# Index-score operands prefetched during the layer-1 projection: feature-tile order, projection staging width, and a held key, query and weight buffer set

A Trainium2 kernel in raw Bass, reviewed for correctness before it was run.

## The reference

~~~python
import math
import jax, jax.numpy as jnp
from jax import lax
import numpy as np
D_MODEL = 1024
BATCH = 1
SEQ = 2048
DEPTH = 2
CHUNK = 64
MEM_LEN = 256
HEAD_DIM = 64
EPS = 1e-6
A_HEADS = 8
A_KV_HEADS = 2
A_WINDOW = 128
A_WIN_CHUNKS = A_WINDOW // CHUNK
B_HEADS = 8
SB_BLOCK = 128
C_HEADS = 16
C_KV_LATENT = 256
IDX_HEADS = 8
IDX_DIM = 64
C_TOPK_MAX = 256
C_BLOCK = 128
M_HEADS = 4
A_W = A_HEADS * HEAD_DIM
A_KVW = A_KV_HEADS * HEAD_DIM
B_W = B_HEADS * HEAD_DIM
C_W = C_HEADS * HEAD_DIM
M_W = M_HEADS * HEAD_DIM
EVEN_SPLITS = (A_W, A_KVW, A_KVW, A_W, B_W, B_W, B_W, B_W, M_W, M_W)
EVEN_IN = sum(EVEN_SPLITS)
EVEN_OUT = A_W + B_W + M_W
ODD_SPLITS = (C_W, C_KV_LATENT, IDX_HEADS * IDX_DIM, IDX_DIM, IDX_HEADS, C_W, M_W, M_W)
ODD_IN = sum(ODD_SPLITS)
ODD_OUT = C_W + M_W
N_EVEN = (DEPTH + 1) // 2
N_ODD = DEPTH // 2
kernel_name = 'hybrid_swa_stickbreak_dsa_memory_trunk'
def rmsnorm(x, g):
    xf = x.astype(jnp.float32)
    y = xf * lax.rsqrt(jnp.mean(xf * xf, axis=-1, keepdims=True) + EPS)
    return (y * g.astype(jnp.float32)).astype(x.dtype)
def alibi_slopes(n):
    return 2.0 ** (-8.0 * jnp.arange(1, n + 1, dtype=jnp.float32) / n)
def split_cols(t, sizes):
    out, off = [], 0
    for s in sizes:
        out.append(t[..., off:off + s])
        off += s
    return out
def sliding_window_sink_attention(q, k, v, sinks):
    B, S = q.shape[:2]
    nc = S // CHUNK
    g = A_HEADS // A_KV_HEADS
    W = A_WIN_CHUNKS * CHUNK
    qc = q.reshape(B, nc, CHUNK, A_KV_HEADS, g, HEAD_DIM)
    kc = k.reshape(B, nc, CHUNK, A_KV_HEADS, HEAD_DIM)
    vc = v.reshape(B, nc, CHUNK, A_KV_HEADS, HEAD_DIM)
    pad = ((0, 0), (A_WIN_CHUNKS - 1, 0), (0, 0), (0, 0), (0, 0))
    kp, vp = jnp.pad(kc, pad), jnp.pad(vc, pad)
    kb = jnp.concatenate([kp[:, i:i + nc] for i in range(A_WIN_CHUNKS)], axis=2)
    vb = jnp.concatenate([vp[:, i:i + nc] for i in range(A_WIN_CHUNKS)], axis=2)
    s = jnp.einsum('bcqhgd,bckhd->bchgqk', qc, kb).astype(jnp.float32) * (HEAD_DIM ** -0.5)
    cidx = jnp.arange(nc)[:, None]
    qpos = cidx * CHUNK + jnp.arange(CHUNK)[None, :]
    kpos = (cidx - (A_WIN_CHUNKS - 1)) * CHUNK + jnp.arange(W)[None, :]
    dist = jnp.abs(qpos[:, :, None] - kpos[:, None, :]).astype(jnp.float32)
    slopes = alibi_slopes(A_HEADS).reshape(A_KV_HEADS, g)
    s = s - slopes[None, None, :, :, None, None] * dist[None, :, None, None, :, :]
    valid = (kpos >= 0)[None, :, None, None, None, :]
    s = jnp.where(valid, s, -jnp.inf)
    sink = jnp.broadcast_to(sinks.astype(jnp.float32).reshape(A_KV_HEADS, g)[None, None, :, :, None, None],
                            s.shape[:-1] + (1,))
    p = jax.nn.softmax(jnp.concatenate([s, sink], axis=-1), axis=-1)[..., :-1]
    o = jnp.einsum('bchgqk,bckhd->bcqhgd', p.astype(v.dtype), vb)
    return o.reshape(B, S, A_W)
def stick_breaking_attention(q, k, v):
    B, S = q.shape[:2]
    scale = HEAD_DIM ** -0.5
    outs = []
    for blk in range(S // SB_BLOCK):
        q0 = blk * SB_BLOCK
        L = q0 + SB_BLOCK
        z = jnp.einsum('bqhd,bkhd->bhqk', q[:, q0:L], k[:, :L]).astype(jnp.float32) * scale
        tpos = q0 + jnp.arange(SB_BLOCK)
        causal = jnp.arange(L)[None, :] < tpos[:, None]
        log_keep = jnp.where(causal, jax.nn.log_sigmoid(-z), 0.0)
        suffix = lax.cumsum(log_keep, axis=3, reverse=True) - log_keep
        a = jnp.where(causal, jnp.exp(jax.nn.log_sigmoid(z) + suffix), 0.0)
        outs.append(jnp.einsum('bhqk,bkhd->bqhd', a.astype(v.dtype), v[:, :L]))
    return jnp.concatenate(outs, axis=1).reshape(B, S, B_W)
def dsa_sparse_attention(q, c_kv, w_uk, w_uv, q_idx, k_idx, w_idx):
    B, S = q.shape[:2]
    top_k = min(C_TOPK_MAX, S // 4)
    slopes = alibi_slopes(C_HEADS)
    spos = jnp.arange(S)
    bidx = jnp.arange(B)[:, None, None]
    idx_scale = (IDX_DIM ** -0.5) * (IDX_HEADS ** -0.5)
    def block(i):
        q0 = i * C_BLOCK
        qb = lax.dynamic_slice_in_dim(q, q0, C_BLOCK, axis=1)
        qib = lax.dynamic_slice_in_dim(q_idx, q0, C_BLOCK, axis=1)
        wib = lax.dynamic_slice_in_dim(w_idx, q0, C_BLOCK, axis=1)
        tpos = q0 + jnp.arange(C_BLOCK)
        admissible = (spos[None, :] // CHUNK) <= (tpos[:, None] // CHUNK)
        isc = jax.nn.relu(jnp.einsum('bqhd,bsd->bqhs', qib, k_idx).astype(jnp.float32))
        isc = jnp.einsum('bqh,bqhs->bqs', wib.astype(jnp.float32), isc) * idx_scale
        isc = jnp.where(admissible[None], isc, -jnp.inf)
        top_val, top_idx = lax.top_k(isc, top_k)
        sel_ok = jnp.isfinite(top_val)
        c_sel = c_kv[bidx, top_idx]
        q_lat = jnp.einsum('bqhd,lhd->bqhl', qb, w_uk)
        s = jnp.einsum('bqhl,bqkl->bqhk', q_lat, c_sel).astype(jnp.float32) * (HEAD_DIM ** -0.5)
        dist = jnp.abs(tpos[None, :, None] - top_idx).astype(jnp.float32)
        s = s - slopes[None, None, :, None] * dist[:, :, None, :]
        s = jnp.where(sel_ok[:, :, None, :], s, -jnp.inf)
        p = jax.nn.softmax(s, axis=-1)
        o_lat = jnp.einsum('bqhk,bqkl->bqhl', p.astype(c_sel.dtype), c_sel)
        return jnp.einsum('bqhl,lhd->bqhd', o_lat, w_uv)
    o = lax.map(block, jnp.arange(S // C_BLOCK))
    return jnp.transpose(o, (1, 0, 2, 3, 4)).reshape(B, S, C_W)
def memory_attention(q, mem_n, w_mem_kv):
    B, M = mem_n.shape[:2]
    mk, mv = split_cols(mem_n @ w_mem_kv, (M_W, M_W))
    mk = mk.reshape(B, M, M_HEADS, HEAD_DIM)
    mv = mv.reshape(B, M, M_HEADS, HEAD_DIM)
    s = jnp.einsum('bshd,bmhd->bhsm', q, mk).astype(jnp.float32) * (HEAD_DIM ** -0.5)
    p = jax.nn.softmax(s, axis=-1)
    o = jnp.einsum('bhsm,bmhd->bshd', p.astype(mv.dtype), mv)
    return o.reshape(q.shape[0], q.shape[1], M_W)
def even_layer(x, mem, norm_g, w_in, sinks, mem_norm_g, w_mem_kv, w_out):
    B, S, _ = x.shape
    h = rmsnorm(x, norm_g)
    qa, ka, va, ga, qb, kb, vb, gb, qm, gm = split_cols(h @ w_in, EVEN_SPLITS)
    oa = sliding_window_sink_attention(qa.reshape(B, S, A_HEADS, HEAD_DIM),
                                       ka.reshape(B, S, A_KV_HEADS, HEAD_DIM),
                                       va.reshape(B, S, A_KV_HEADS, HEAD_DIM), sinks)
    ob = stick_breaking_attention(qb.reshape(B, S, B_HEADS, HEAD_DIM),
                                  kb.reshape(B, S, B_HEADS, HEAD_DIM),
                                  vb.reshape(B, S, B_HEADS, HEAD_DIM))
    om = memory_attention(qm.reshape(B, S, M_HEADS, HEAD_DIM), rmsnorm(mem, mem_norm_g), w_mem_kv)
    y = jnp.concatenate([oa * jax.nn.silu(ga), ob * jax.nn.silu(gb), om * jax.nn.silu(gm)], axis=-1)
    return x + y @ w_out
def odd_layer(x, mem, norm_g, w_in, kv_norm_g, w_uk, w_uv, mem_norm_g, w_mem_kv, w_out):
    B, S, _ = x.shape
    h = rmsnorm(x, norm_g)
    qc, ckv, qi, ki, wi, gc, qm, gm = split_cols(h @ w_in, ODD_SPLITS)
    ckv = rmsnorm(ckv, kv_norm_g)
    oc = dsa_sparse_attention(qc.reshape(B, S, C_HEADS, HEAD_DIM), ckv, w_uk, w_uv,
                              qi.reshape(B, S, IDX_HEADS, IDX_DIM), ki, wi)
    om = memory_attention(qm.reshape(B, S, M_HEADS, HEAD_DIM), rmsnorm(mem, mem_norm_g), w_mem_kv)
    y = jnp.concatenate([oc * jax.nn.silu(gc), om * jax.nn.silu(gm)], axis=-1)
    return x + y @ w_out
def setup_inputs(seed: int = 0) -> dict:
    key = jax.random.key(seed)
    ks = jax.random.split(key, 20)
    def nrm(k, shape, scale):
        return jax.random.normal(k, shape, jnp.float32) * scale
    return {
        'x': nrm(ks[0], (BATCH, SEQ, D_MODEL), 1.0),
        'mem': nrm(ks[1], (BATCH, MEM_LEN, D_MODEL), 1.0),
        'e_norm': 1.0 + nrm(ks[2], (N_EVEN, D_MODEL), 0.02),
        'e_w_in': nrm(ks[3], (N_EVEN, D_MODEL, EVEN_IN), D_MODEL ** -0.5),
        'e_sinks': nrm(ks[4], (N_EVEN, A_HEADS), 0.5),
        'e_mem_norm': 1.0 + nrm(ks[5], (N_EVEN, D_MODEL), 0.02),
        'e_w_mem_kv': nrm(ks[6], (N_EVEN, D_MODEL, 2 * M_W), D_MODEL ** -0.5),
        'e_w_out': nrm(ks[7], (N_EVEN, EVEN_OUT, D_MODEL), EVEN_OUT ** -0.5),
        'o_norm': 1.0 + nrm(ks[8], (N_ODD, D_MODEL), 0.02),
        'o_w_in': nrm(ks[9], (N_ODD, D_MODEL, ODD_IN), D_MODEL ** -0.5),
        'o_kv_norm': 1.0 + nrm(ks[10], (N_ODD, C_KV_LATENT), 0.02),
        'o_w_uk': nrm(ks[11], (N_ODD, C_KV_LATENT, C_HEADS, HEAD_DIM), C_KV_LATENT ** -0.5),
        'o_w_uv': nrm(ks[12], (N_ODD, C_KV_LATENT, C_HEADS, HEAD_DIM), C_KV_LATENT ** -0.5),
        'o_mem_norm': 1.0 + nrm(ks[13], (N_ODD, D_MODEL), 0.02),
        'o_w_mem_kv': nrm(ks[14], (N_ODD, D_MODEL, 2 * M_W), D_MODEL ** -0.5),
        'o_w_out': nrm(ks[15], (N_ODD, ODD_OUT, D_MODEL), ODD_OUT ** -0.5),
        'final_norm': 1.0 + nrm(ks[16], (D_MODEL,), 0.02),
    }
def reference(x, mem, e_norm, e_w_in, e_sinks, e_mem_norm, e_w_mem_kv, e_w_out,
              o_norm, o_w_in, o_kv_norm, o_w_uk, o_w_uv, o_mem_norm, o_w_mem_kv, o_w_out,
              final_norm):
    h = x
    for layer in range(DEPTH):
        i = layer // 2
        if layer % 2 == 0:
            h = even_layer(h, mem, e_norm[i], e_w_in[i], e_sinks[i], e_mem_norm[i],
                           e_w_mem_kv[i], e_w_out[i])
        else:
            h = odd_layer(h, mem, o_norm[i], o_w_in[i], o_kv_norm[i], o_w_uk[i], o_w_uv[i],
                          o_mem_norm[i], o_w_mem_kv[i], o_w_out[i])
    return rmsnorm(h, final_norm)
_drawn_inputs = setup_inputs
def setup_inputs(seed=0):
    import zlib
    import numpy as np
    out = dict(_drawn_inputs(seed))
    spreads = {}
    factors = {'e_sinks': 3.945,
     'e_mem_norm': 5.96,
     'o_kv_norm': 8.0,
     'o_mem_norm': 8.0,
     'final_norm': 2.862}
    for name, (base, spread) in spreads.items():
        noise = np.random.default_rng([zlib.crc32(name.encode()), seed]).standard_normal(out[name].shape)
        drawn = base * np.exp(spread * noise) if base else spread * noise
        out[name] = __import__('jax').numpy.asarray(drawn.astype(out[name].dtype))
    for name, factor in factors.items():
        out[name] = (out[name] * factor).astype(out[name].dtype)
    return out
~~~

## The kernel before

This version passed the check below.

Parts that the change does not touch are left out, as marked.

~~~python
from contextlib import ExitStack
import concourse.bass as bass
from concourse import mybir
F32 = mybir.dt.float32
BF16 = mybir.dt.bfloat16
F32R = mybir.dt.float32r
I32 = mybir.dt.int32
U32 = mybir.dt.uint32
U8 = mybir.dt.uint8
ALU = mybir.AluOpType
ACT = mybir.ActivationFunctionType
AX_X = mybir.AxisListType.X
P = 128
S = 2048
D = 1024
NT = S // P
HD = 64
EPS = 1e-6
MEM = 256
TOPK = 256
LAT = 256
A_HEADS, B_HEADS, C_HEADS, I_HEADS, M_HEADS = 8, 8, 16, 8, 4
SCALE = HD ** -0.5
IDX_SCALE = (HD ** -0.5) * (I_HEADS ** -0.5)
MASKED = -1.0e30
NEVER = -3.0e38
YW = 1280
BANK = 512
SIGN = 0x80000000
PIECE = 1024
PB = PIECE // P
GB = BANK // P
FM0 = {"qa": 0, "ka": 4, "qb": 5, "kb": 9, "qm": 13}
FM1 = {"qi": 0, "ki": 4, "qc": 5, "qm": 13}
NFM = 15
HT = S // 2
def slopes(n):
    return [2.0 ** (-8.0 * h / n) for h in range(1, n + 1)]
def chunks(n, w):
    return [(a, min(w, n - a)) for a in range(0, n, w)]
class Scope:
    made = 0
    def __init__(self, nc):
        self.nc = nc
        self.ctx = ExitStack()
        Scope.made += 1
# ... lines 47 to 50 left out
    def __exit__(self, *e):
# ... lines 52 to 61 left out
        self.ctx.close()
    def close(self):
        self.__exit__(None, None, None)
    def sb(self, name, shape, dt=F32, side=None):
        return self.ctx.enter_context(self.nc.sbuf_tensor(self.tag + name, shape, dt, side=side))
    def ps(self, name, shape, dt=F32):
        return self.ctx.enter_context(self.nc.psum_tensor(self.tag + name, shape, dt))
    def sem(self, name):
        self.taken.append(self.ctx.enter_context(self.nc.semaphore(self.tag + name)))
# ... lines 71 to 157 left out
    elif n // 2 == 1:
        for k in range(2):
            body(0, k)
    if n % 2:
        body(n // 2, 0)
def split_matmuls(nc, out, sta, mov, last):
    n = len(sta)
    for j, ((sh, sl), (mh, ml)) in enumerate(zip(sta, mov)):
        nc.tensor.matmul(out, sh, mh, start=(j == 0), stop=False)
        nc.tensor.matmul(out, sh, ml, start=False, stop=False)
        ins = nc.tensor.matmul(out, sl, mh, start=False, stop=(j == n - 1))
    ins.then_inc(last, 1)
def project(nc, srcT, KT, T, w_fm, nfm, fm_scale, fm_out, tm_jobs, WW=2 * P, beside=None, fetch=(), fetched_from=0):
    gw = min(BANK, T)
    ng = T // gw
    nt = T // P
    TG = 2
    fetch_parts = (T - fetched_from) // gw if fetch else 0
    widths = [sum(width for _, _, width, _ in job) for job in tm_jobs]
    pieces_by = [16 * sum(len(job) for job in tm_jobs[:n + 1]) for n in range(len(tm_jobs))]
    seg = T // len(srcT[0])
    def tokens(j, t0, n):
        return tuple(part[t0 // seg][:, j, t0 % seg:t0 % seg + n] for part in srcT)
    with Scope(nc) as sc:
        raw = sc.sb("w", [P, KT, WW])
        w = [raw[:, :, k * P:(k + 1) * P] for k in range(2)]
        wh = [sc.sb(f"wh{k}", [P, KT, WW], F32R) for k in range(2)]
        wl = [sc.sb(f"wl{k}", [P, KT, WW], F32R) for k in range(2)]
        parts = [sc.sb(f"parts{k}", [P, 2, gw], F32R) for k in range(4)]
        scale = sc.sb("scale", [P, 2])
        ready = sc.sb("ready", [P, 1])
        gate = sc.sb("gate", [P, 1])
        rows = [t[:].bitcast(F32) for t in parts]
        acc = [sc.ps(f"acc{k}", [P, BANK]) for k in range(4)]
        w_in = sc.sems("w_in", 2)
        wide_in = sc.sem("wide_in")
        set_up = sc.sem("set_up")
# ... lines 195 to 206 left out
        with nc.Block() as block:
            @block.sync
            def _(sp):
                sp.sem_inc(w_split, 2)
                def step(i, k):
                    sp.wait_ge(w_split, i * 2 + k + 1)
                    sp.dma_start(w[k], w_fm[bass.ds(i * 2 + k, 1), :, :, :]
                                 .rearrange("a p k m -> p (a k) m")).then_inc(w_in[k], 16)
                if fetch:
                    for n in range(2):
# ... lines 217 to 220 left out
                            sp.dma_start(t[:, :, part], d[:, :, part]).then_inc(fetched[a], 16)
                    for n in range(2, nfm):
                        step(n // 2, n % 2)
                else:
                    in_pairs(sp, nfm, step)
                for n, job in enumerate(tm_jobs):
                    x0 = 0
                    sp.wait_ge(w_split, nfm + n + 2)
                    for wd, _, width, _ in job:
                        sp.dma_start(raw[:, :, x0:x0 + width], wd.rearrange("(k p) n -> p k n", p=P)
                                     ).then_inc(wide_in, 16)
                        x0 += width
            def low_parts(i, k):
                for g in range(ng):
                    nc.gpsimd.wait_ge(raw_made, (i * 2 + k) * ng + g + 5)
                    b = (k * ng + g) % 4
                    nc.gpsimd.tensor_tensor(parts[b][:, 1, :], parts[b][:, 1, :].bitcast(F32),
                                            parts[b][:, 0, :].bitcast(F32), ALU.subtract).then_inc(lo_made, 1)
            def weights(eng, ops, low_parts):
                eng.sem_inc(used, 2)
                ops.memset(ready[:], 0.0).then_inc(set_up, 1)
                eng.wait_ge(set_up, 1)
                def split(m, k, src, arrived, count, width):
                    eng.wait_ge(used, m + 1)
                    eng.wait_ge(arrived, count)
                    ops.tensor_tensor(gate[:], ready[:], ready[:], ALU.add)
                    ops.tensor_copy(wh[k][:, :, 0:width], src).then_inc(w_hi, 1)
                    eng.wait_ge(w_hi, m + 1)
                    ops.tensor_tensor(wl[k][:, :, 0:width], src,
# ... lines 250 to 278 left out
            def _(pe):
                pe.sem_inc(raw_made, 4)
                pe.sem_inc(rowed, 4)
                def step(i, k):
                    pe.wait_ge(w_split, i * 2 + k + 3)
                    for g in range(ng):
                        r = (i * 2 + k) * ng + g
                        bank = (k * ng + g) % 4
                        if fetch and g * gw >= fetched_from:
                            pe.wait_ge(fetched[(g * gw - fetched_from) // gw], 16 * len(fetch))
                        pe.wait_ge(raw_made, r + 1)
                        split_matmuls(nc, acc[bank][:, 0:gw],
# ... lines 291 to 296 left out
                for n, width in enumerate(widths):
                    m = nfm + n
                    pe.wait_ge(w_split, m + 3)
                    for t in range(nt):
# ... lines 301 to 304 left out
                        split_matmuls(nc, acc[r % 4][:, 0:width], [tokens(j, t * P, P) for j in range(KT)],
                                      [(wh[m % 2][:, j, 0:width], wl[m % 2][:, j, 0:width]) for j in range(KT)],
                                      summed)
                    pe.wait_ge(summed, ng * nfm + (n + 1) * nt)
                    pe.sem_inc(used, 1)
            @block.scalar
            def _(act):
                for k in range(4):
                    act.sem_inc(stored[k], 16)
                def store(i, k, g):
# ... lines 315 to 317 left out
                    act.dma_start(fm_out[:, bass.ds((i * 2 + k) * P, P), g * gw:(g + 1) * gw].rearrange(
                        "n p t -> p n t"), parts[b][:].bitcast(F32)).then_inc(stored[b], 16)
                def step(i, k):
                    nc.scalar.copy(scale[:, k:k + 1], fm_scale[:, bass.ds(i * 2 + k, 1)]).then_inc(scale_set, 1)
                    act.wait_ge(scale_set, i * 2 + k + 1)
                    for g in range(ng):
                        b = (k * ng + g) % 4
                        act.wait_ge(stored[b], (i * 32 + k * 16 + 16) if ng == 4 else (i * 16 + 16))
                        act.wait_ge(summed, (i * 2 + k) * ng + g + 1)
                        nc.scalar.mul(parts[b][:, 0, :], acc[b][:, 0:gw], scale[:, k:k + 1])
# ... lines 328 to 334 left out
                for k in range(4):
                    act.wait_ge(stored[k], 16 * (fm_uses[k] + 1))
                sent = [0] * 4
                for n, job in enumerate(tm_jobs):
                    for t in range(nt):
                        r = n * nt + t
                        q = r // TG
                        if r % TG == 0 and sent[q % 4]:
                            act.wait_ge(rows_out[q % 4], sent[q % 4])
                        act.wait_ge(summed, ng * nfm + r + 1)
                        x0 = 0
                        for _, _, width, silu in job:
# ... lines 347 to 361 left out
def project_halves(nc, hT, late_dram, w_fm, nfm, fm_scale, fm_out, jobs_of, beside, between, ramp):
    KT, WW, TG = D // P, 2 * P, 2
# ... lines 364 to 368 left out
    NU, NE = 2 * per, 2 * per_half
# ... lines 370 to 389 left out
    with Scope(nc) as sc:
# ... lines 391 to 415 left out
        with nc.Block() as block:
            @block.sync
            def _(sp):
                def load(u):
                    half, n, of_rows = unit(u)
                    k = place[u][1]
                    if of_rows:
                        sp.wait_ge(w_split, u)
                        x0 = 0
                        for wd, _, w, _ in jobs[half][n - nfm]:
                            sp.dma_start(raw[:, :, x0:x0 + w], wd.rearrange("(k p) n -> p k n", p=P)
                                         ).then_inc(w_in[k], 16)
                            x0 += w
                    else:
# ... lines 430 to 544 left out
def latent_products(nc, c, ckv, gain, w_keys, w_values, kc, vc, search, keys):
    KT, CH, NP, NF, NV = LAT // P, 4, NT // 2, 8, 4
    NE = CH * (NF + NV * CH)
    per = NF + NV * CH
    TG, NR = 2, 5
# ... lines 550 to 821 left out
def first_norms(nc, c, x, mem, gains, w_keys, w_values, km, vm, hT):
    KT, MT, NX, R, TPB, MH = D // P, MEM // P, NT, 8, 3, MEM
    NP = MT + NX // 2
    NI, NU = 2 * NP, 4
    FIRST = 6
    with Scope(nc) as sc:
# ... lines 828 to 874 left out
        with nc.Block() as block:
            @block.sync
            def _(sp):
                def rows(q):
# ... lines 879 to 881 left out
                    if q:
                        sp.dma_start(xs[q % (R // 2)][:], src.rearrange("(t p) d -> p t d", p=P)).then_inc(x_in[q], 16)
                    else:
                        for t in range(2):
                            sp.dma_start(xs[0][:, t, :], src[t * P:(t + 1) * P, :]).then_inc(first_in[t], 16)
                def weights(u):
                    if u >= 2:
                        sp.wait_ge(w_split, u - 1)
                    if u % 2 == 0:
                        for n in range(2):
                            sp.dma_start(raw[0][:, :, n * P:(n + 1) * P],
                                         w_keys[u // 2][n:n + 1, :, :, :].rearrange("a p k m -> p (a k) m")
                                         ).then_inc(w_in[u], 16)
                    else:
                        sp.dma_start(raw[1][:], w_values[u // 2].rearrange("(k p) n -> p k n", p=P)
                                     ).then_inc(w_in[u], 16)
                rows(0)
                sp.dma_start(g[0][:], gains[0].broadcast_to([P, D])).then_inc(g_in[0], 16)
# ... lines 900 to 911 left out
            def _(pool):
                def split(u):
                    pool.wait_ge(w_in[u], 16 * (2 if u % 2 == 0 else 1))
                    if u >= 2:
                        pool.wait_ge(summed, 2 * (u - 1))
                    hi, lo = w_parts[u % 2]
                    nc.gpsimd.tensor_copy(hi, raw[u % 2][:]).then_inc(w_hi, 1)
                    pool.wait_ge(w_hi, u + 1)
                    nc.gpsimd.tensor_tensor(lo, raw[u % 2][:], hi.bitcast(F32), ALU.subtract).then_inc(w_split, 1)
                def low_part(e):
                    pool.wait_ge(emptied, e + 1)
# ... lines 923 to 934 left out
            def _(act):
# ... lines 936 to 949 left out
                def store(e):
                    u, n = layer_of(e), e % 2
                    if of_keys(e):
                        act.wait_ge(lo_made, 2 * u + n + 1)
                        act.dma_start(km[u][:, n * P:(n + 1) * P, :].rearrange("n p t -> p n t"),
                                      parts[e % 4][:].bitcast(F32)).then_inc(stored[e % 4], 16)
                    else:
                        act.wait_ge(emptied, e + 1)
                        act.dma_start(vm[u][n * P:(n + 1) * P, :], parts[e % 4][:, 0, :].bitcast(F32)
                                      ).then_inc(stored[e % 4], 16)
                def evacuate(e):
                    act.wait_ge(summed, e + 1)
                    if e >= 4:
                        act.wait_ge(stored[e % 4], 16)
                    if of_keys(e):
                        nc.scalar.copy(parts[e % 4][:, 0, :], acc[e % 2][:, 0:MH])
# ... lines 966 to 990 left out
                for k in range(4):
                    act.wait_ge(stored[k], 32)
            @block.vector
            def _(dve):
                def mean(q):
                    dve.wait_ge(squared, 2 * q + 2)
                    nc.vector.tensor_scalar(rms[:, 2 * q:2 * q + 2], ss[:, 2 * q:2 * q + 2], 1.0 / D, EPS,
                                            ALU.mult, ALU.add).then_inc(mean_made, 1)
                def normalize(i):
                    nc.vector.scalar_tensor_tensor(out=tile(i), in0=tile(i), scalar=rstd[:, i:i + 1],
# ... lines 1001 to 1036 left out
                    if n == 0:
                        pe.wait_ge(w_split, u + 1)
                        pe.wait_ge(evacuated, 2 * layer_of(e) + 2)
                    if e >= 2:
                        pe.wait_ge(emptied, e - 1)
                    rows, cols = (w, m) if of_keys(e) else (m, w)
                    split_matmuls(nc, acc[e % 2][:, 0:MH], [tuple(t[:, j, half] for t in rows) for j in range(KT)],
                                  [tuple(t[:, j, :] for t in cols) for j in range(KT)], summed)
                for i in range(NI):
                    turn(i)
                    if FIRST <= i < FIRST + 8:
                        product(i - FIRST)
class Unit:
    def __init__(self, j, hh, b, kbs):
        self.j, self.hh, self.b, self.kbs = j, hh, b, kbs
class Group:
    def __init__(self, ui, u, a, m, first, last):
        self.ui, self.u, self.a, self.m, self.first, self.last = ui, u, a, m, first, last
def shares(n, of_vector):
    who = ["v" if of_vector(k) else "s" for k in range(n)]
    return who, [who[:k + 1].count(who[k]) for k in range(n)], {w: who.count(w) for w in "vs"}
class FirstKeys:
    def __init__(self, nc, sc, k):
        self.k = k
        self.kh = sc.sb("kh", [P, PIECE], F32R, side="right")
        self.kl = sc.sb("kl", [P, PIECE], F32R, side="right")
        self.keys_in = sc.sem("keys_in")
    def load(self, sp):
        for half in range(2):
            rows = slice(half * HD, half * HD + HD)
            for to, rd in ((self.kh, self.k[0]), (self.kl, self.k[1])):
                sp.dma_start(to[rows, :].bitcast(F32).rearrange("d (x k) -> d x k", x=M_HEADS),
                             rd.rearrange("(x d) k -> d x k", x=M_HEADS)).then_inc(self.keys_in, 16)
TURNS = [[0, 1], [2, 3], *([b] for b in range(NT - 1, 7, -1)), [7, 6], [5, 4]]
BLOCKS = [b for turn in TURNS for b in turn]
# ... lines 1072 to 1089 left out
class PairTiles:
    def __init__(self, nc, sc, q_rows, k_rows, vals, gates, side=None, ones=0):
        self.rows, self.vals, self.gates, self.width = (*q_rows, *k_rows), vals, gates, HD + ones
        self.cols = [sc.sb(n, [P, S], F32R, side) for n in ("qh", "ql", "kh", "kl")]
# ... lines 1094 to 1104 left out
    def load_part(self, sp, p, part):
        arrived = self.part_in[4 if part == 0 and p % 2 else part]
        for n, d in enumerate(self.rows):
            sp.dma_start(self.tile(n, p, part).bitcast(F32),
                         d[p * P:(p + 1) * P, part * BANK:(part + 1) * BANK]).then_inc(arrived, 16)
    def wait_part(self, pe, p, part):
        if part == 0:
            pe.wait_ge(self.part_in[4 if p % 2 else 0], (p // 2 + 1) * 64)
        else:
            pe.wait_ge(self.part_in[part], (p + 1) * 64)
    def load_values(self, sp, v, p, arrived):
        if self.width == HD:
            sp.dma_start(v[:], token_view(self.vals, p * P, P)).then_inc(arrived, 16)
            return
        for hh in range(2):
            x0 = hh * self.width
            sp.dma_start(v[:, :, x0:x0 + HD], token_view(self.vals, p * P + hh * HD, HD)).then_inc(arrived, 16)
    def load(self, sp):
        self.load_part(sp, 0, 0)
        self.load_values(sp, self.v, 0, self.v_in)
# ... lines 1125 to 1127 left out
    def score(self, nc, gs, banks, stop=True):
        for n, (q, k) in enumerate(((0, 2), (1, 2), (0, 3))):
            for g, bank in zip(gs, banks):
                u, half = g.u, slice(g.u.hh * HD, (g.u.hh + 1) * HD)
                query = self.tile(q, u.j, u.b // GB)[half, u.b % GB * P:(u.b % GB + 1) * P]
                last = nc.tensor.matmul(bank[:, 0:g.m * P], query, self.tile(k, u.j, g.a // GB)[half, 0:g.m * P],
                                        start=(n == 0), stop=(n == 2 and stop))
        return last
def score_group(nc, out, qs, kh, kl, b, k0, w, stop=True):
    qb = qs[:, b * P:(b + 1) * P]
    nc.tensor.matmul(out, qb, kh[:, k0:k0 + w], start=True, stop=False)
# ... lines 1139 to 1155 left out
def sparse_attention(nc, c, fm, kc, vc, gc, y, scores, ahead, tiles):
    slope = slopes(C_HEADS)
    PAIRS, SW = C_HEADS // 2, ahead.width
    units, gs = paired_groups(PAIRS)
    NG, LEAD, EXP_LEAD, R, US, BATCH, TB = len(gs), 16, 6, 16, 32, 4, 8
    PER_PAIR = NG // PAIRS
# ... lines 1162 to 1167 left out
    with Scope(nc) as sc:
# ... lines 1169 to 1200 left out
        with nc.Block() as block:
# ... lines 1202 to 1236 left out
            def _(pe):
                seen = set()
                def score(k):
# ... lines 1240 to 1245 left out
                    if k >= 4:
                        pe.wait_ge(biased, k - 2)
                    ahead.score(nc, pair, [s_ps[x % 4] for x in (k, k + 1)]).then_inc(scored, 2)
                def turn(n):
                    pe.wait_ge(exp_made, n + 2)
# ... lines 1251 to 1386 left out
def stick_breaking(nc, c, fm, vals, gates, y_dram, ahead, tiles):
    PAIRS = B_HEADS // 2
    units, gs = paired_groups(PAIRS)
    NG, LEAD, SCAN_LEAD, R, BATCH, TB = len(gs), 8, 6, 12, 4, 8
    PER_PAIR = NG // PAIRS
    CAP = 4 * S
# ... lines 1393 to 1605 left out
def short_attention(nc, c, sets, ahead, keys=None):
    HS = 4
    W = 2 * P
    NS, NPT = len(sets), len(HeadSet.parts)
    NQ = NS * NT
    NP = 2 * NQ
    LEAD, R, US = 4, 4, 4
    per = 2 * NT
    with Scope(nc) as sc:
        NB = min(NS, 2)
# ... lines 1616 to 1654 left out
        with nc.Block() as block:
# ... lines 1656 to 1701 left out
            def _(pe):
                def score(p):
# ... lines 1704 to 1712 left out
                    if keys and p == 0:
                        pe.wait_ge(keys.keys_in, 64)
                    if p >= LEAD:
                        pe.wait_ge(exp_made, p - LEAD + 1)
# ... lines 1717 to 1815 left out
            def _(dve):
# ... lines 1817 to 1854 left out
                for a in range(2):
                    nc.vector.tensor_copy(windows[:, a, :], c.window[:])
                nc.vector.tensor_scalar(nsink[:], c.sink[:], -1.0, None, ALU.mult).then_inc(tables, 1)
                dve.wait_ge(tables, 1)
                maxima(0)
                maxima(1)
                for n in range(NQ):
                    if n >= 1:
                        output(n - 1)
                    copy_out(dve, nc.vector.tensor_copy, 2 * n + 1, taken_v)
                    if n + 2 < NQ:
                        maxima(n + 2)
                output(NQ - 1)
def index_scores(nc, c, fm, scores):
    pieces = [(b, a, m) for b in range(2, NT) for a, m in chunks(b + 1, PB)]
    per_head = len(pieces)
    units = [(h, b, a, m) for h in range(I_HEADS) for b, a, m in pieces]
    EARLY = 6 * P
    first_late = [(b + 1) * P > EARLY for _, b, _, _ in units].index(True)
    with Scope(nc) as sc:
        qs = [sc.sb(f"qs{k}", [P, S], F32R) for k in range(2)]
        kh = sc.sb("kh", [P, S], F32R)
        kl = sc.sb("kl", [P, S], F32R)
        w_rows = sc.sb("w_rows", [I_HEADS, 2, S])
        w = sc.sb("w", [P, NT, I_HEADS])
        pos = [sc.sb(f"pos{k}", [P, PIECE]) for k in range(4)]
        s_ps = [sc.ps(f"s{k}", [P, PIECE]) for k in range(4)]
        loaded = sc.sems("loaded", 2)
        early_in = sc.sem("early_in")
        keys_in = sc.sem("keys_in")
        w_in = sc.sem("w_in")
        w_sum = sc.sem("w_sum")
        w_turned = sc.sem("w_turned")
        w_made = sc.sem("w_made")
        scored = sc.sem("scored")
        clipped = sc.sem("clipped")
        added = sc.sem("added")
        with nc.Block() as block:
            @block.sync
            def _(sp):
                def load_queries(h, x0, x1, arrived):
                    for n, rows in enumerate(head_rows(fm, 0, h // 2, h % 2, FM1["qi"])):
                        sp.dma_start(qs[h % 2][n * HD:(n + 1) * HD, x0:x1].bitcast(F32), rows[:, x0:x1]
                                     ).then_inc(arrived, 16)
                def load_keys(x0, x1, arrived):
                    for r in range(2):
                        for t, d in ((kh, fm[0]), (kl, fm[1])):
                            sp.dma_start(t[r * HD:(r + 1) * HD, x0:x1].bitcast(F32),
                                         d[FM1["ki"] * P:FM1["ki"] * P + HD, x0:x1]).then_inc(arrived, 16)
                load_keys(0, EARLY, early_in)
                load_queries(0, 0, EARLY, early_in)
                sp.dma_start(w_rows[:], fm[:, FM1["ki"] * P + HD:FM1["ki"] * P + HD + I_HEADS, :].rearrange(
                    "n h t -> h n t")).then_inc(w_in, 16)
                load_keys(EARLY, S, keys_in)
                load_queries(0, EARLY, S, keys_in)
                for h in range(1, I_HEADS):
                    if h >= 2:
                        sp.wait_ge(scored, (h - 1) * per_head)
                    load_queries(h, 0, S, loaded[h % 2])
            @block.tensor
            def _(pe):
                pe.wait_ge(early_in, 96)
                for ui, (h, b, a, m) in enumerate(units):
                    if h and ui % per_head == 0:
                        pe.wait_ge(loaded[h % 2], (h - 1) // 2 * 32 + 32)
                    if ui == first_late:
                        pe.wait_ge(keys_in, 96)
                    if ui == 3:
                        pe.wait_ge(w_sum, 1)
                        for t in range(NT):
                            last = nc.tensor.transpose(s_ps[3][:, t * I_HEADS:(t + 1) * I_HEADS],
                                                       w_rows[:, 0, t * P:(t + 1) * P], c.ident[0:I_HEADS, 0:I_HEADS])
                        last.then_inc(w_turned, 1)
                        pe.wait_ge(w_made, 1)
                    if ui >= 4:
                        pe.wait_ge(clipped, ui - 3)
                    for x, wd in chunks(m * P, BANK):
                        last = score_group(nc, s_ps[ui % 4][:, x:x + wd], qs[h % 2], kh, kl, b, a * P + x, wd)
                    last.then_inc(scored, 1)
            @block.scalar
            def _(act):
                for ui, (h, b, a, m) in enumerate(units):
                    act.wait_ge(scored, ui + 1)
                    if ui >= 4:
                        act.wait_ge(added, ui - 3)
                    nc.scalar.activation(pos[ui % 4][:, 0:m * P], s_ps[ui % 4][:, 0:m * P], ACT.Relu
                                         ).then_inc(clipped, 1)
            @block.vector
            def _(dve):
                dve.wait_ge(w_in, 16)
                nc.vector.tensor_tensor(w_rows[:, 0, :], w_rows[:, 0, :], w_rows[:, 1, :], ALU.add
                                        ).then_inc(w_sum, 1)
                dve.wait_ge(w_turned, 1)
                nc.vector.tensor_scalar(w[:], s_ps[3][:, 0:NT * I_HEADS].rearrange("p (t n) -> p t n", t=NT),
                                        IDX_SCALE, None, ALU.mult).then_inc(w_made, 1)
                dve.wait_ge(w_made, 1)
                for ui, (h, b, a, m) in enumerate(units):
                    dst, src = scores(b)[:, a * P:(a + m) * P], pos[ui % 4][:, 0:m * P]
                    dve.wait_ge(clipped, ui + 1)
                    if h == 0:
                        nc.vector.tensor_scalar(dst, src, w[:, b, h:h + 1], None, ALU.mult).then_inc(added, 1)
                    else:
                        dve.wait_ge(added, ui - per_head + 1)
                        nc.vector.scalar_tensor_tensor(out=dst, in0=src, scalar=w[:, b, h:h + 1], in1=dst,
                                                       op0=ALU.mult, op1=ALU.add).then_inc(added, 1)
class Search:
    B0 = TOPK // P
    NB = NT - B0
    ND = 10
    NA = NB - ND
    EARLY = 6
    PER = 7
    def __init__(self, nc, sc, scores):
        self.nc, self.scores = nc, scores
        self.scratch = sc.sb("scratch", [P, 2, PIECE])
        junk = self.scratch[:, 0, :].bitcast(U8)
# ... lines 1971 to 1992 left out
    def start(self, dve):
# ... lines 1994 to 1999 left out
        self.link(dve, v.memset(self.bit[:], SIGN))
    def as_float(self, dve, src):
        v = self.nc.vector
        self.link(dve, v.tensor_scalar(self.flip[:], src[:], 31, 0xFFFFFFFF, ALU.arith_shift_right, ALU.bitwise_xor))
# ... lines 2004 to 2025 left out
    def balances(self, act, upto, signs):
        NA, ND = self.NA, self.ND
# ... lines 2028 to 2069 left out
    def distances(self, dve):
# ... lines 2071 to 2075 left out
        for b in range(self.B0):
            L = (b + 1) * P
# ... lines 2078 to 2084 left out
    def steps(self, n, even, rank):
# ... lines 2086 to 2092 left out
        def rooms():
            return v.tensor_scalar(room, rk[:, L - 1:L], room, 0.5, ALU.add, ALU.mult)
        def late():
            return v.tensor_scalar(rk, rk, room, 2.0 ** -126, ALU.is_gt, ALU.mult)
        def leave():
# ... lines 2098 to 2115 left out
class FirstTiles:
    def __init__(self, nc, sc, y_dram, w_out, side=None):
        self.y_dram, self.w_out = y_dram, w_out
        self.y = sc.sb("y0", [P, YW], F32, side)
# ... lines 2120 to 2122 left out
    def load_weights(self, sp):
        for j in range(2):
            sp.dma_start(self.w[j][:], self.w_out[j * P:(j + 1) * P, :]).then_inc(self.w_in[j], 16)
    def load_rows(self, sp):
        sp.dma_start(self.y[:], self.y_dram[0:P, :]).then_inc(self.y_in, 16)
def out_project(nc, c, y_dram, w_out, resid, gain, ahead, h_dst=None, early=None, late_dram=None, out=None):
    KY, KD = YW // P, D // P
    XN = 1 if early else 2
    with Scope(nc) as sc:
# ... lines 2132 to 2173 left out
        with nc.Block() as block:
# ... lines 2175 to 2228 left out
            def _(pe):
# ... lines 2230 to 2248 left out
                def product(n, half):
                    x0 = half * BANK
                    if half == 0:
                        pe.wait_ge(y_taken, n + 1)
                        if n >= 2:
                            pe.wait_ge(added, n - 1)
                    o = o_ps[n % 2][:, x0:x0 + BANK]
                    for j in range(KY):
# ... lines 2257 to 2275 left out
            def _(act):
                def weights_hi(j):
                    act.wait_ge(w_in[j], 16)
                    nc.scalar.copy(wh[:, j, :], raw[j % len(raw)][:]).then_inc(w_hi, 1)
                def y_hi_part(n):
                    act.wait_ge(y_turned, n + 1)
# ... lines 2282 to 2284 left out
                def square(n):
                    act.wait_ge(added, n + 1)
                    if early and n >= 1:
                        act.wait_ge(x_turned, n)
# ... lines 2289 to 2314 left out
            def _(dve):
# ... lines 2316 to 2323 left out
                def residual(n):
                    dve.wait_ge(summed, 2 * n + 2)
                    dve.wait_ge(x_in[n % 3], n // 3 * 16 + 16)
                    nc.vector.tensor_tensor(h[n % 3][:], o_ps[n % 2][:], h[n % 3][:], ALU.add).then_inc(added, 1)
                def normalize(n):
                    dve.wait_ge(squared, n + 1)
# ... lines 2330 to 2336 left out
                    nc.vector.scalar_tensor_tensor(out=xn[n % XN][:], in0=h[n % 3][:], scalar=rstd[:, n:n + 1],
                                                   in1=g[:], op0=ALU.mult, op1=ALU.mult).then_inc(normed, 1)
                def x_low_part(n):
                    dve.wait_ge(x_hi, n + 1)
# ... lines 2341 to 2347 left out
                for n in range(NT + 1):
# ... lines 2349 to 2352 left out
                    if n >= 1:
                        normalize(n - 1)
                        if early:
                            x_low_part(n - 1)
def head_rows(fm, i, j, hh, tile):
    return [fm[n, bass.ds((i * 2 + j + tile) * P + hh * HD, HD), :] for n in range(2)]
def token_view(d, col, w):
    return d.rearrange("(t p) n -> p t n", p=P)[:, :, bass.ds(col, w)]
def memory_heads(fm, km, vm, gm, y, ycol):
    q0 = FM0["qm"] * P
    return HeadSet([fm[n, q0:q0 + M_HEADS * HD, :] for n in range(2)], [km[n] for n in range(2)],
                   token_view(vm, 0, 2 * P), token_view(gm, 0, 2 * P), token_view(y, ycol, 2 * P),
                   [SCALE] * M_HEADS, False, 0)
def window_heads(fm, va, ga, y, i):
    q0, k0 = FM0["qa"] * P + 4 * i * HD, FM0["ka"] * P + i * HD
    return HeadSet([fm[n, q0:q0 + 4 * HD, :] for n in range(2)], [fm[n, k0:k0 + HD, :] for n in range(2)],
                   token_view(va, i * HD, HD), token_view(ga, i * 2 * P, 2 * P), token_view(y, i * 2 * P, 2 * P),
                   slopes(A_HEADS)[4 * i:4 * i + 4], True, 4 * i)
def trunk(nc, a, out):
    def dram(name, shape):
        return nc.dram_tensor(name, shape, F32, kind="Internal").ap()
# ... lines 2374 to 2386 left out
    kc, vc = parts("kc", (C_HEADS * HD, S)), dram("vc", (S, C_HEADS * HD))
    def wide(WW, *parts):
        jobs, room = [], 0
        for w, c0, od, width, silu in parts:
# ... lines 2391 to 2399 left out
    with Scope(nc) as top:
# ... lines 2401 to 2411 left out
            ahead = PairTiles(nc, sc, [fm0[n, q0:k0, :] for n in range(2)],
                              [fm0[n, k0:k0 + B_HEADS * HD, :] for n in range(2)], vb, gb, side="right")
            short_attention(nc, c, [window_heads(fm0, va, ga, y0, 0), window_heads(fm0, va, ga, y0, 1),
                                    memory_heads(fm0, km0, vm0, gm0, y0, (A_HEADS + B_HEADS) * HD)], ahead)
            first = Scope(nc)
            tiles = FirstTiles(nc, first, y0, a["e_w_out"][0])
            stick_breaking(nc, c, fm0, vb, gb, y0, ahead, tiles)
        w, scale, QC = a["o_w_in"][0], c.fm_scale1, FM1["qc"]
        early = Scope(nc)
        hT = [early.sb(f"hT{k}", [P, D // P, HT], F32R, side="right") for k in range(2)]
        out_project(nc, c, y0, a["e_w_out"][0], x, a["o_norm"], tiles, h_dst=h1, early=hT, late_dram=late_dram)
        first.close()
        with Scope(nc) as sc:
            late = [sc.sb(f"late{k}", [P, D // P, HT], F32R) for k in range(2)]
            project(nc, list(zip(hT, late)), D // P, S, a["o_fm"][0:QC], QC, scale[:, 0:QC], fm1[:, 0:QC * P, :],
                    [], fetch=[(t[:].bitcast(F32), d) for t, d in zip(late, late_dram)], fetched_from=HT)
        with Scope(nc) as sc:
            all_scores = sc.sb("scores", [P, P * (NT * (NT + 1) // 2)])
            def scores(b):
                o = P * (b * (b + 1) // 2)
                return all_scores[:, o:o + (b + 1) * P]
            index_scores(nc, c, fm1, scores)
            with Scope(nc) as sel:
                search = Search(nc, sel, scores)
                wide_slots, slots = 2 * (NFM - QC), 6 * (HT // P)
                lead, span, after = 3, 2 * wide_slots + slots, 20
                def between(act, half, e, spare):
                    gone = lead + half * span + e + 1 + min(e + 1, wide_slots)
                    bits, rest = search.NA * 32, gone - (lead + 2 * span - after + 5)
                    due = min(bits, -(-bits * gone // (lead + 2 * span - after)))
                    if rest > 0:
                        due += min(search.NB, 2 * rest)
                    search.balances(act, due, spare)
                def jobs_of(half):
# ... lines 2446 to 2472 left out
        first.close()
def tiles(w, starts):
    import numpy as np
    return np.ascontiguousarray(np.stack([w[:, s:s + P].reshape(-1, P, P).transpose(1, 0, 2) for s in starts]))
def kernel(**inputs):
    import numpy as _np
    import concourse.bacc as _bacc
    from concourse import mybir as _mybir
    from concourse.bass_utils import run_bass_kernel_spmd as _run
    nc = _bacc.Bacc("TRN2", target_bir_lowering=False, num_devices=1)
    arrays = {k: _np.ascontiguousarray(v) for k, v in inputs.items()}
    e, o = arrays["e_w_in"][0], arrays["o_w_in"][0]
    arrays["e_fm"] = tiles(e, [0, 128, 256, 384, 512] + list(range(1280, 2304, 128)) + [3328, 3456])
    arrays["o_fm"] = tiles(o, list(range(1280, 1793, 128)) + list(range(0, 1024, 128)) + [2888, 3016])
    arrays["e_mem_k"] = tiles(arrays["e_w_mem_kv"][0], [0, 128])
    arrays["o_mem_k"] = tiles(arrays["o_w_mem_kv"][0], [0, 128])
    arrays["o_uk"] = tiles(arrays.pop("o_w_uk")[0].reshape(LAT, C_HEADS * HD), list(range(0, 1024, 128)))
    aps = {k: nc.dram_tensor("in_" + k, v.shape, _mybir.dt.from_np(v.dtype), kind="ExternalInput").ap()
           for k, v in arrays.items()}
    out = nc.dram_tensor("out_0", (1, S, D), _mybir.dt.float32, kind="ExternalOutput").ap()
    trunk(nc, aps, out)
    r = _run(nc, [{"in_" + k: v for k, v in arrays.items()}], core_ids=[0])
    return r.results[0]["out_0"]
~~~

## The change

The index-score stage used to start cold, loading its keys, first query head and head weights itself. The change moves the `ki` tile to the front of the layer-1 projection, ahead of the `qi` tiles. `project` can then reload keys, weights and head-0 queries into a right-side `FirstIndex` buffer while its remaining tiles are still computed. The head weights are now loaded as 128 rows of (head, block), so one full transpose replaces sixteen small ones. Narrower split-weight buffers (`WW=P`) pay for the extra space.

~~~diff
--- before.py
+++ after.py
@@ -30,9 +30,9 @@
 PIECE = 1024
 PB = PIECE // P
 GB = BANK // P
 FM0 = {"qa": 0, "ka": 4, "qb": 5, "kb": 9, "qm": 13}
-FM1 = {"qi": 0, "ki": 4, "qc": 5, "qm": 13}
+FM1 = {"ki": 0, "qi": 1, "qc": 5, "qm": 13}
 NFM = 15
 HT = S // 2
 def slopes(n):
     return [2.0 ** (-8.0 * h / n) for h in range(1, n + 1)]
@@ -166,9 +166,9 @@
         nc.tensor.matmul(out, sh, mh, start=(j == 0), stop=False)
         nc.tensor.matmul(out, sh, ml, start=False, stop=False)
         ins = nc.tensor.matmul(out, sl, mh, start=False, stop=(j == n - 1))
     ins.then_inc(last, 1)
-def project(nc, srcT, KT, T, w_fm, nfm, fm_scale, fm_out, tm_jobs, WW=2 * P, beside=None, fetch=(), fetched_from=0):
+def project(nc, srcT, KT, T, w_fm, nfm, fm_scale, fm_out, tm_jobs, WW=2 * P, beside=None, fetch=(), fetched_from=0, ahead=None):
     gw = min(BANK, T)
     ng = T // gw
     nt = T // P
     TG = 2
@@ -178,9 +178,9 @@
     seg = T // len(srcT[0])
     def tokens(j, t0, n):
         return tuple(part[t0 // seg][:, j, t0 % seg:t0 % seg + n] for part in srcT)
     with Scope(nc) as sc:
-        raw = sc.sb("w", [P, KT, WW])
+        raw = sc.sb("w", [P, KT, max(WW, 2 * P)])
         w = [raw[:, :, k * P:(k + 1) * P] for k in range(2)]
         wh = [sc.sb(f"wh{k}", [P, KT, WW], F32R) for k in range(2)]
         wl = [sc.sb(f"wl{k}", [P, KT, WW], F32R) for k in range(2)]
         parts = [sc.sb(f"parts{k}", [P, 2, gw], F32R) for k in range(4)]
@@ -229,8 +229,13 @@
                     for wd, _, width, _ in job:
                         sp.dma_start(raw[:, :, x0:x0 + width], wd.rearrange("(k p) n -> p k n", p=P)
                                      ).then_inc(wide_in, 16)
                         x0 += width
+                if ahead:
+                    for n, load in enumerate((ahead.load_keys, ahead.load_queries)):
+                        for k in range(4):
+                            sp.wait_ge(stored[k], 16 * (n + 2))
+                        load(sp)
             def low_parts(i, k):
                 for g in range(ng):
                     nc.gpsimd.wait_ge(raw_made, (i * 2 + k) * ng + g + 5)
                     b = (k * ng + g) % 4
@@ -1045,8 +1050,27 @@
                 for i in range(NI):
                     turn(i)
                     if FIRST <= i < FIRST + 8:
                         product(i - FIRST)
+class FirstIndex:
+    def __init__(self, nc, sc, fm):
+        self.fm = fm
+        self.kh, self.kl, self.q = (sc.sb(name, [P, S], F32R, side="right") for name in ("kh", "kl", "q"))
+        self.w_rows = sc.sb("w_rows", [P, 2, P], side="right")
+        self.keys_in = sc.sem("keys_in")
+        self.w_in = sc.sem("w_in")
+        self.q_in = sc.sem("q_in")
+    def load_keys(self, sp):
+        k0 = FM1["ki"] * P
+        for r in range(2):
+            for t, d in ((self.kh, self.fm[0]), (self.kl, self.fm[1])):
+                sp.dma_start(t[r * HD:(r + 1) * HD, :].bitcast(F32), d[k0:k0 + HD, :]).then_inc(self.keys_in, 16)
+        for n in range(2):
+            sp.dma_start(self.w_rows[:, n, :], self.fm[n, k0 + HD:k0 + HD + I_HEADS, :].rearrange(
+                "h (t p) -> (h t) p", p=P)).then_inc(self.w_in, 16)
+    def load_queries(self, sp):
+        for n, rows in enumerate(head_rows(self.fm, 0, 0, 0, FM1["qi"])):
+            sp.dma_start(self.q[n * HD:(n + 1) * HD, :].bitcast(F32), rows).then_inc(self.q_in, 16)
 class Unit:
     def __init__(self, j, hh, b, kbs):
         self.j, self.hh, self.b, self.kbs = j, hh, b, kbs
 class Group:
@@ -1864,26 +1888,19 @@
                     copy_out(dve, nc.vector.tensor_copy, 2 * n + 1, taken_v)
                     if n + 2 < NQ:
                         maxima(n + 2)
                 output(NQ - 1)
-def index_scores(nc, c, fm, scores):
+def index_scores(nc, c, fm, scores, ahead):
     pieces = [(b, a, m) for b in range(2, NT) for a, m in chunks(b + 1, PB)]
     per_head = len(pieces)
     units = [(h, b, a, m) for h in range(I_HEADS) for b, a, m in pieces]
-    EARLY = 6 * P
-    first_late = [(b + 1) * P > EARLY for _, b, _, _ in units].index(True)
     with Scope(nc) as sc:
-        qs = [sc.sb(f"qs{k}", [P, S], F32R) for k in range(2)]
-        kh = sc.sb("kh", [P, S], F32R)
-        kl = sc.sb("kl", [P, S], F32R)
-        w_rows = sc.sb("w_rows", [I_HEADS, 2, S])
-        w = sc.sb("w", [P, NT, I_HEADS])
+        qs = [ahead.q, sc.sb("q1", [P, S], F32R)]
+        kh, kl, w_rows = ahead.kh, ahead.kl, ahead.w_rows
+        w = sc.sb("w", [P, I_HEADS * NT])
         pos = [sc.sb(f"pos{k}", [P, PIECE]) for k in range(4)]
         s_ps = [sc.ps(f"s{k}", [P, PIECE]) for k in range(4)]
         loaded = sc.sems("loaded", 2)
-        early_in = sc.sem("early_in")
-        keys_in = sc.sem("keys_in")
-        w_in = sc.sem("w_in")
         w_sum = sc.sem("w_sum")
         w_turned = sc.sem("w_turned")
         w_made = sc.sem("w_made")
         scored = sc.sem("scored")
@@ -1891,41 +1908,24 @@
         added = sc.sem("added")
         with nc.Block() as block:
             @block.sync
             def _(sp):
-                def load_queries(h, x0, x1, arrived):
-                    for n, rows in enumerate(head_rows(fm, 0, h // 2, h % 2, FM1["qi"])):
-                        sp.dma_start(qs[h % 2][n * HD:(n + 1) * HD, x0:x1].bitcast(F32), rows[:, x0:x1]
-                                     ).then_inc(arrived, 16)
-                def load_keys(x0, x1, arrived):
-                    for r in range(2):
-                        for t, d in ((kh, fm[0]), (kl, fm[1])):
-                            sp.dma_start(t[r * HD:(r + 1) * HD, x0:x1].bitcast(F32),
-                                         d[FM1["ki"] * P:FM1["ki"] * P + HD, x0:x1]).then_inc(arrived, 16)
-                load_keys(0, EARLY, early_in)
-                load_queries(0, 0, EARLY, early_in)
-                sp.dma_start(w_rows[:], fm[:, FM1["ki"] * P + HD:FM1["ki"] * P + HD + I_HEADS, :].rearrange(
-                    "n h t -> h n t")).then_inc(w_in, 16)
-                load_keys(EARLY, S, keys_in)
-                load_queries(0, EARLY, S, keys_in)
                 for h in range(1, I_HEADS):
                     if h >= 2:
                         sp.wait_ge(scored, (h - 1) * per_head)
-                    load_queries(h, 0, S, loaded[h % 2])
+                    for n, rows in enumerate(head_rows(fm, 0, h // 2, h % 2, FM1["qi"])):
+                        sp.dma_start(qs[h % 2][n * HD:(n + 1) * HD, :].bitcast(F32), rows
+                                     ).then_inc(loaded[h % 2], 16)
             @block.tensor
             def _(pe):
-                pe.wait_ge(early_in, 96)
+                pe.wait_ge(w_sum, 1)
+                nc.tensor.transpose(s_ps[3][:, 0:P], w_rows[:, 0, :], c.ident[:]).then_inc(w_turned, 1)
+                pe.wait_ge(ahead.keys_in, 64)
+                pe.wait_ge(ahead.q_in, 32)
                 for ui, (h, b, a, m) in enumerate(units):
                     if h and ui % per_head == 0:
                         pe.wait_ge(loaded[h % 2], (h - 1) // 2 * 32 + 32)
-                    if ui == first_late:
-                        pe.wait_ge(keys_in, 96)
                     if ui == 3:
-                        pe.wait_ge(w_sum, 1)
-                        for t in range(NT):
-                            last = nc.tensor.transpose(s_ps[3][:, t * I_HEADS:(t + 1) * I_HEADS],
-                                                       w_rows[:, 0, t * P:(t + 1) * P], c.ident[0:I_HEADS, 0:I_HEADS])
-                        last.then_inc(w_turned, 1)
                         pe.wait_ge(w_made, 1)
                     if ui >= 4:
                         pe.wait_ge(clipped, ui - 3)
                     for x, wd in chunks(m * P, BANK):
@@ -1940,23 +1940,23 @@
                     nc.scalar.activation(pos[ui % 4][:, 0:m * P], s_ps[ui % 4][:, 0:m * P], ACT.Relu
                                          ).then_inc(clipped, 1)
             @block.vector
             def _(dve):
-                dve.wait_ge(w_in, 16)
+                dve.wait_ge(ahead.w_in, 32)
                 nc.vector.tensor_tensor(w_rows[:, 0, :], w_rows[:, 0, :], w_rows[:, 1, :], ALU.add
                                         ).then_inc(w_sum, 1)
                 dve.wait_ge(w_turned, 1)
-                nc.vector.tensor_scalar(w[:], s_ps[3][:, 0:NT * I_HEADS].rearrange("p (t n) -> p t n", t=NT),
-                                        IDX_SCALE, None, ALU.mult).then_inc(w_made, 1)
+                nc.vector.tensor_scalar(w[:], s_ps[3][:, 0:P], IDX_SCALE, None, ALU.mult).then_inc(w_made, 1)
                 dve.wait_ge(w_made, 1)
                 for ui, (h, b, a, m) in enumerate(units):
                     dst, src = scores(b)[:, a * P:(a + m) * P], pos[ui % 4][:, 0:m * P]
+                    weight = w[:, h * NT + b:h * NT + b + 1]
                     dve.wait_ge(clipped, ui + 1)
                     if h == 0:
-                        nc.vector.tensor_scalar(dst, src, w[:, b, h:h + 1], None, ALU.mult).then_inc(added, 1)
+                        nc.vector.tensor_scalar(dst, src, weight, None, ALU.mult).then_inc(added, 1)
                     else:
                         dve.wait_ge(added, ui - per_head + 1)
-                        nc.vector.scalar_tensor_tensor(out=dst, in0=src, scalar=w[:, b, h:h + 1], in1=dst,
+                        nc.vector.scalar_tensor_tensor(out=dst, in0=src, scalar=weight, in1=dst,
                                                        op0=ALU.mult, op1=ALU.add).then_inc(added, 1)
 class Search:
     B0 = TOPK // P
     NB = NT - B0
@@ -2420,18 +2420,21 @@
         early = Scope(nc)
         hT = [early.sb(f"hT{k}", [P, D // P, HT], F32R, side="right") for k in range(2)]
         out_project(nc, c, y0, a["e_w_out"][0], x, a["o_norm"], tiles, h_dst=h1, early=hT, late_dram=late_dram)
         first.close()
+        held = Scope(nc)
+        index = FirstIndex(nc, held, fm1)
         with Scope(nc) as sc:
             late = [sc.sb(f"late{k}", [P, D // P, HT], F32R) for k in range(2)]
             project(nc, list(zip(hT, late)), D // P, S, a["o_fm"][0:QC], QC, scale[:, 0:QC], fm1[:, 0:QC * P, :],
-                    [], fetch=[(t[:].bitcast(F32), d) for t, d in zip(late, late_dram)], fetched_from=HT)
+                    [], WW=P, fetch=[(t[:].bitcast(F32), d) for t, d in zip(late, late_dram)], fetched_from=HT, ahead=index)
         with Scope(nc) as sc:
             all_scores = sc.sb("scores", [P, P * (NT * (NT + 1) // 2)])
             def scores(b):
                 o = P * (b * (b + 1) // 2)
                 return all_scores[:, o:o + (b + 1) * P]
-            index_scores(nc, c, fm1, scores)
+            index_scores(nc, c, fm1, scores, index)
+            held.close()
             with Scope(nc) as sel:
                 search = Search(nc, sel, scores)
                 wide_slots, slots = 2 * (NFM - QC), 6 * (HT // P)
                 lead, span, after = 3, 2 * wide_slots + slots, 20
@@ -2482,9 +2485,9 @@
     nc = _bacc.Bacc("TRN2", target_bir_lowering=False, num_devices=1)
     arrays = {k: _np.ascontiguousarray(v) for k, v in inputs.items()}
     e, o = arrays["e_w_in"][0], arrays["o_w_in"][0]
     arrays["e_fm"] = tiles(e, [0, 128, 256, 384, 512] + list(range(1280, 2304, 128)) + [3328, 3456])
-    arrays["o_fm"] = tiles(o, list(range(1280, 1793, 128)) + list(range(0, 1024, 128)) + [2888, 3016])
+    arrays["o_fm"] = tiles(o, [1792] + list(range(1280, 1792, 128)) + list(range(0, 1024, 128)) + [2888, 3016])
     arrays["e_mem_k"] = tiles(arrays["e_w_mem_kv"][0], [0, 128])
     arrays["o_mem_k"] = tiles(arrays["o_w_mem_kv"][0], [0, 128])
     arrays["o_uk"] = tiles(arrays.pop("o_w_uk")[0].reshape(LAT, C_HEADS * HD), list(range(0, 1024, 128)))
     aps = {k: nc.dram_tensor("in_" + k, v.shape, _mybir.dt.from_np(v.dtype), kind="ExternalInput").ap()
~~~

## The check

The check is the build for the chip, then a run in the instruction-level simulator with its race detector on. The run must end, and the outputs must be finite and agree with the reference within bounds. The ways it can end:

A. it passes
B. a data race: two accesses to the same memory (SBUF, PSUM or DRAM) that nothing orders, a PSUM bank conflict among them
C. a semaphore race: a wait that different increments can meet, or an increment or clear that is not ordered with a wait and can change what the wait sees
D. deadlock or hang: instructions wait on each other for ever, whether the build finds the cycle, the simulator stops, or the run times out
E. NaN or inf turns up in an output or on the way
F. wrong values: finite, but they differ from the reference by more than the check allows
G. a read of memory that was never written or still holds another tile's data, or an access out of bounds
H. the build refuses the kernel: no space, an operand or instruction that the hardware rules do not allow, or a check of the builder such as low-precision accumulation
I. the chip stops the program with an error

## The review, before the run

**Tile order.** The odd-layer columns are qc 0–1023, ckv 1024–1279, qi 1280–1791, ki 1792–1855, wi 1856–1863. The new list is `[1792] + list(range(1280, 1792, 128))`, so tile 0 holds ki and wi and tiles 1–4 hold qi. That matches `"ki": 0, "qi": 1`, and `"qc": 5` is unmoved, so the `QC` split still covers five tiles. `head_rows(fm, 0, h // 2, h % 2, FM1["qi"])` gives row (h//2 + 1)·128 + (h%2)·64, which is right. The construction of `c.fm_scale1` is not shown. It would matter only if it gave qi or ki a special scale, and `IDX_SCALE` is applied to `w` instead.

**DRAM write then read.** ACT stores feature tiles and SP reads them back. With T=2048, ng=4 and b=g, so each `stored[b]` gets 16 at the start and 16 per tile. The SP waits are `16 * (n + 2)`: 32 means tile 0 is stored and 48 means tile 1 is stored, checked on all four semaphores. Keys and weights need only tile 0, and head 0 needs only tile 1. Later stores touch other rows.

**Can another increment meet that wait?** Before refilling `parts[b]`, ACT waits for `i * 32 + k * 16 + 16`, so the store of tile m+1 is issued only after tile m has landed. One store per semaphore is in flight, and the value 32 has a single source.

**Deadlock.** SP reaches the new waits after issuing every weight load and fetch, and there are no row jobs. Nothing in the block waits on the index loads.

**Arrival counts.** `keys_in` gets 4 DMAs, 64, and PE waits 64. `q_in` gets 2, 32, and PE waits 32. `w_in` gets 2, 32, and DVE waits 32. Each wait asks for the full total. These semaphores live in `held`, not in the project scope that closes first.

**Query double buffer.** Head 1 goes to `q1` at once. Head 2 overwrites `ahead.q` only after `scored` reaches `per_head`. The `loaded` waits run 32, 32, 64, 64, and so on, as before.

**Weight layout.** `"h (t p) -> (h t) p"` has h stride 2048 = 16·128, so the merge is legal. The 128×128 destination is fully written for both n. The transpose gives column h·16+t, and `w[:, h * NT + b:h * NT + b + 1]` reads that column. The hi+lo sum and the scaling are elementwise as before, so top-k selection is not disturbed.

**PSUM.** The transpose writes all 128×128 of the `s_ps[3]` region that DVE reads after `w_turned`. Units 0–2 use tiles 0–2, each two banks of its own. Unit 3 waits for `w_made` before writing tile 3. No bank is shared in flight, and no unwritten column is read.

**Space.** In `project`: hT 64 KiB, late 64, raw 8, wh 8, wl 8, parts 16, index 25, about 193 KiB plus constants. The old `index_scores` peak was hT 64 + scores 68 + 64.5 = 196.5 KiB plus the same constants, and it built. The new `index_scores` needs about 181.5. `raw` remains 256 wide through `max(WW, 2 * P)`, so both `w[k]` slices exist. The 128-wide `wh` and `wl` fit every feature tile, and the wide path is not taken.

**Lifetimes.** `held` opens after `early` on the right side and closes before it, so that side remains last-in first-out. Closing it while left-side `scores` is open mirrors `first.close()` with `early` open. PE and DVE have waited on all three held semaphores before they are released, and `index_scores` has ended by then.

**Least trust.** The SP read-back in `project` against the `stored` counts deserves the least, followed by the unseen lines there that might assume the old `WW`. The counts close the first. The visible slices `0:width` make the second unlikely.

Chances: A 0.87, B 0.03, C 0.02, D 0.01, E 0.01, F 0.02, G 0.01, H 0.03, I 0.00.

Forecast: A.

## The result

The version passed the check. It also gave the right result on a Trainium2 chip.

## Which parts matter

Each of these was run through the same check:

- the change without its part at lines 1872 to 1909 (from `EARLY = 6 * P`) of the kernel before: was refused by the build ("AssertionError: ran out of SBUF while allocating tensor s17_w (dt.float32[128, 16, 8]); need 512B, have 256B (base=137952, top=138208) /   line 2518, in kernel: trunk(nc, aps, out) /   line 2457, in trunk: index_scores(nc, c, fm1, scores, index)")

## Why

**Room in SBUF.** This is the one place a run decides. With the part from `EARLY = 6 * P` left out, the build refused at `s17_w (dt.float32[128, 16, 8])` with "need 512B, have 256B (base=137952, top=138208)". The shape is the old `w`, so `index_scores` still made its own queries, keys and rows while `FirstIndex` was open.

The bytes fit that reading. Below `w` stand `scores` 69,632 and the old `qs`, `kh`, `kl`, `w_rows` 49,152. That leaves 19,168 of the base for everything older. The right side holds `hT` 65,536 and the index set 25,600. The shortage was larger than 256 bytes, since the four `pos` tiles, 16,384 in all, came next.

In the shipped version `qs = [ahead.q, sc.sb("q1", [P, S], F32R)]` and `kh, kl, w_rows = ahead.kh, ahead.kl, ahead.w_rows` remove the second copies. The left side then ends near 113,888, under 138,208.

By the same figures `project` ends near 125,664 with `WW=P`, lines left out aside. With the default `WW`, `wh` and `wl` grow by 16,384 together, to about 142,048, which would not fit (not run). `max(WW, 2 * P)` keeps `raw` wide enough for `w[1]`, which is columns 128 to 255.

**Read-back of stored tiles.** ACT's DMAs write `fm_out` and SP's DMAs read it, so the completion semaphores must order them. Each `stored[k]` starts at 16 and gains 16 per tile, because four token groups use four buffers. `sp.wait_ge(stored[k], 16 * (n + 2))` is 32 before the keys and 48 before the queries. All four semaphores are awaited, so all 2,048 tokens have landed. A count of `n + 1` would let the key load pass before tile 0 is stored and race with it (not run).

**Tile order.** The waits rely on ki and wi being tile 0 and head 0 of qi lying in tile 1. `FM1` and `[1792] + list(range(1280, 1792, 128))` changed together. Changing only `FM1` would read head 0 of qi as keys and give finite wrong scores; changing only the list would leave the key load reading tile 4, whose store the waits do not cover (neither run).

**Weight columns.** `"h (t p) -> (h t) p"` puts head h, block t on partition h·16+t. All 128 rows are written, so the full transpose reads nothing unwritten. The result is read as `w[:, h * NT + b:h * NT + b + 1]`. Keeping the old block-major order would pair scores with the wrong weights (not run).

**PSUM.** The transpose uses `s_ps[3]`; units 0 to 2 use the other three tiles. Unit 3 writes tile 3 only after `pe.wait_ge(w_made, 1)`, which DVE signals after reading it.

**Reuse and release.** Head 2 overwrites `ahead.q` after `scored` reaches `per_head`. The held semaphores reach 64, 32 and 32 and each is awaited in full before `held.close()`.

**Not settled.** The left-out run tests room only. For the ordering the evidence is the passing check and the code, with no variant that removes a wait. The bodies of `Scope` and of the ACT store are partly left out above.

## On a chip

The chip run gave the right result, so little is left open, though nothing shown says how many runs or which DMA timings it covered. The cross-queue read-back rests on the code's waits: the Trainium skill, page "DMA: Bandwidth & Descriptors", says a shared queue or engine does not order two DMAs and that only the full semaphore count shows the data has landed.

## The review in hindsight

The forecast was right. The step that decided it was working out the `stored` counts, 32 for tile 0 and 48 for tile 1, and then showing from `i * 32 + k * 16 + 16` that no other store can supply them.

The space count was also sound: 193 KiB in `project` against an old peak of 196.5 KiB that had built with the same constants. The refused run agrees with that method. By the review's own figures, `hT`, the scores, the held set and the old `index_scores` tiles up to `w` come to 205.5 KiB, and the constants deduced from the error add about 18.7, just past 224.

One small gap: the review did not say how much of the margin comes from `WW=P`. With the old width `project` would need about 209 KiB, beyond the peak that was known to build. It placed least trust in the read-back, while the only refusal shown came from SBUF room.

## What to carry to other kernels

When loads move into an earlier stage, add up SBUF for each stage during which the new buffers stay open, and check that the later stage has dropped its own copies; in the refused run, leaving them in broke the build. When one engine's DMA reads back DRAM that another engine's DMA wrote, work out the completion counts per tile and check that the wait needs the full total, because by the Trainium skill's "DMA: Bandwidth & Descriptors" page queue order is no substitute.
